# A change to a kernel

A Trainium2 kernel in raw Bass. Each change is traced through the code before it is run; then its result is given, and at the end why.

## The inputs

From the reference program:

~~~python
D_MODEL = 1024
BATCH = 1
SEQ = 256
DEPTH = 2
N_META = 16
LEAD = 128
PAD = LEAD - N_META
Q_BLOCK = 128
CHUNK = 64
EPS = 1e-6
NEG_INF = -1e30
MLA_HEADS = 8
MLA_Q_LORA = 256
MLA_KV_LORA = 128
MLA_NOPE = 64
MLA_ROPE = 32
MLA_V = 64
MLA_QK = MLA_NOPE + MLA_ROPE
MLA_VW = MLA_HEADS * MLA_V
ROPE_THETA = 10000.0
GLA_HEADS = 4
GLA_DK = 64
GLA_DV = 128
GLA_KW = GLA_HEADS * GLA_DK
GLA_VW = GLA_HEADS * GLA_DV
GLA_GATE_RANK = 16
GLA_GATE_NORM = 16.0
HGRN_HEADS = 4
HGRN_DK = 128
HGRN_DV = 128
HGRN_KW = HGRN_HEADS * HGRN_DK
HGRN_VW = HGRN_HEADS * HGRN_DV
N_BRANCH = 3
IN_SPLITS = (MLA_Q_LORA, MLA_KV_LORA, MLA_ROPE, GLA_KW, GLA_KW, GLA_VW, GLA_GATE_RANK, GLA_VW, HGRN_KW, HGRN_KW, HGRN_VW, HGRN_VW, N_BRANCH * D_MODEL)
IN_COLS = sum(IN_SPLITS)
D_FF = 2816
N_EXPERTS = 8
TOP_K = 2
D_EXPERT = 3584
MOE_BLOCK = 128
N_DENSE = (DEPTH + 1) // 2
N_MOE = DEPTH // 2
kernel_name = 'hybrid_mla_gla_hgrn2_moe_block'
~~~

The reference program's inputs, by name, type and shape:

~~~text
x: float32 [1, 256, 1024]
meta_tokens: float32 [16, 1024]
attn_norm: float32 [2, 1024]
w_in: float32 [2, 1024, 7088]
mla_cq_norm: float32 [2, 256]
w_mla_uq: float32 [2, 256, 768]
mla_ckv_norm: float32 [2, 128]
w_mla_ukv: float32 [2, 128, 1024]
mla_q_norm: float32 [2, 96]
mla_k_norm: float32 [2, 96]
w_gla_g2: float32 [2, 16, 256]
b_gla_g: float32 [2, 256]
gla_o_norm: float32 [2, 128]
hgrn_lower_bounds: float32 [2, 512]
hgrn_o_norm: float32 [2, 128]
w_mla_o: float32 [2, 512, 1024]
w_gla_o: float32 [2, 512, 1024]
w_hgrn_o: float32 [2, 512, 1024]
w_out: float32 [2, 1024, 1024]
ffn_norm: float32 [2, 1024]
w_ff_gate: float32 [1, 1024, 2816]
w_ff_up: float32 [1, 1024, 2816]
w_ff_down: float32 [1, 2816, 1024]
w_router: float32 [1, 1024, 8]
b_router: float32 [1, 8]
w_exp_gate: float32 [1, 8, 1024, 3584]
w_exp_up: float32 [1, 8, 1024, 3584]
w_exp_down: float32 [1, 8, 3584, 1024]
~~~

## The kernel

This version passes the check below. Parts that the changes do not touch are left out, as marked.

~~~python
from contextlib import ExitStack
import concourse.bass as bass
import numpy as np
from concourse import mybir
F32, F32R, I32 = mybir.dt.float32, mybir.dt.float32r, mybir.dt.int32
ALU = mybir.AluOpType
ACT = mybir.ActivationFunctionType
AX = mybir.AxisListType
P = 128
D = 1024
KD = D // P
META = 16
SEQ = 256
T = META + SEQ
DEPTH = 2
EPS = 1e-6
NEG = -1e30
GUARD = 40.0
HEADS, NOPE, ROPE, VDIM = 8, 64, 32, 64
QK = NOPE + ROPE
CH = 64
NCH = 5
LP = NCH * CH
OFF = CH - META
GLA_DK = 64
FF = 2816
NF = FF // P
NE = 8
DE = 3584
SWAP = np.roll(np.arange(ROPE), ROPE // 2)
COL = dict(dq=0, dkv=256, kr=384, gq=416, gk=672, gv=928, gd=1440, r=1456,
           hq=1968, hf=2480, hi=2992, hg=3504, gate=4016)
BLOCKS = ((0, META), (META, P), (META + P, P))
RAW, HI, LOOK, LOOK_LO = 6, 4, 3, 2
MRAW = 14
TWO = 2
SLOTS = MRAW // TWO
AHEAD = 2
ROWS = 32
N_T = 3
HALVES = (2, 3)
CAPS = tuple(ROWS * n for n in HALVES)
CAP = ROWS * N_T
PAIR_CAP = sum(CAPS)
FIRST_T = (0, HALVES[0])
TILES = sum(HALVES)
NQ = P // ROWS
MAX_PAIRS = 8
DQ = D // NQ
STRIPS = ((0, 1024), (1024, 1024), (2048, 1024), (3072, 512))
WIDE = STRIPS[:-1]
BOTH = 2
HALF_P = P // 2
N_DN = DE // P // 2
def expert_order():
    order, ends = [], []
    for s in range(len(WIDE)):
        for which in range(2):
            order += [(s, which, kt) for kt in range(0, KD, 2)]
            ends.append(len(order) - 1)
    order += [(len(WIDE), BOTH, kt) for kt in range(0, KD, 2)]
    ends += [len(order) - 1] * 2
    return order, ends[0::2], ends[1::2]
GATE_UP, GATE_END, UP_END = expert_order()
GU = len(GATE_UP)
ITEM = GU + N_DN
PAIR = 2 * ITEM
SCATTER_AT = 8
GATHER_AT = 12
TURNED_AT = 16
LOOP_SLOT = 16
MORE = (-1, 64, 128, 192, 1e9), (0, 64, 96, 160, 224)
FEW = (1, 1, 1, 1, 0), (1, -1, 1, 1, 1)
MANY = (0, 0, 0, 0, 0), (0, 1, 0, 0, 0)
STEPS = len(FEW[0])
def h_block(f):
    s = min(f // 8, len(WIDE))
    return s, f - 8 * s
def turned_at(s, t, j, tiles):
    return STRIPS[s][0] * tiles // NQ + (t * (4 if s == len(WIDE) else 8) + j) * ROWS
def hidden_row(b):
    s, j = h_block(b)
    if s < len(WIDE):
        q, f = divmod(np.arange(P), ROWS)
        return STRIPS[s][0] + DQ * q + ROWS * j + f
    back, p = divmod(np.arange(P), HALF_P)
    q, f = divmod(p, ROWS)
    return STRIPS[s][0] + DQ * q + P * (1 - back) + ROWS * j + f
PCOL = {}
def param_columns():
    at = 0
    for name, n in (("attn", 8), ("ffn", 8), ("cq", 2), ("ckv", 1), ("qn", 1), ("kn", 1), ("bg", 2),
                    ("glao", 1), ("hgrno", 1), ("lb", 4)):
        PCOL[name] = at
        at += n
    return at
NPAR = param_columns()
def chunk_cols(c):
    if c == 0:
        return slice(OFF, CH), slice(0, META)
    return slice(c * CH, (c + 1) * CH), slice(META + (c - 1) * CH, META + c * CH)
def live(layer, kind):
    return slice(META if layer == DEPTH - 1 and kind in ("gate", "r", "hg", "wo", "wout") else 0, T)
def asks(layer):
    return META if layer == DEPTH - 1 else 0
def layer_jobs(layer):
    def run(kind, *which):
        return [(kind, i) for i in which]
# ... lines 109 to 118 left out
def ff_jobs(layer):
    jobs = []
    for f in range(NF):
        jobs += [("fg", f), ("fu", f)]
    jobs += [("fd", 3 * m + j) for m in range(8) for j in range(3)]
    return [(layer, k, i) for k, i in jobs]
def tile_shape(kind, i):
    if kind == "wo":
        return 4, 256
    if kind == "fd":
        return min(8, NF - 8 * (i % 3)), P
    return KD, P
# ... lines 131 to 157 left out
def mla_steps(layer):
    out = [("ss", 0), ("vm", 0)]
    for h in range(0, HEADS, 2):
        for s in ("qk", "nrm", "sc", "rc", "pt"):
            out += [(s, h), (s, h + 1)]
        out += [("pv", h + 1)]
    return [(layer, s, i) for s, i in out + [("ot", t) for t in range(4)]]
def la_steps(layer, unit):
    if unit == 0:
        at = [("gz", 0, 3), ("scan", 0, 5), ("mul1", 0, 10), ("mul2", 0, 12), ("mul3", 0, 14)]
        vt = 20
    else:
        at = [("pre", 0, 5), ("scan", 0, 6), ("mul1", 0, 9), ("mul2", 0, 11), ("mul3", 0, 12)]
# ... lines 171 to 180 left out
LATE = dict(ss=(0, 1), vm=(1, 0), qk=(0, 1), nrm=(0, 1), sc=(2, 1), rc=(1, 0), pt=(1, 1), pv=(0, 1),
# ... lines 182 to 191 left out
        at = 2 * (g0 + kinds.index(("gd", 0))) + 2
# ... lines 193 to 202 left out
        for unit, first in enumerate((("gd", 0), ("f", 0), ("f", 2))):
# ... lines 204 to 210 left out
        for engine, late in zip(shares, (0, *LATE.get(s[1], (0, 0)))):
            shares[engine].setdefault(slot + late, []).append(s)
    return jobs, shares
def bass_hybrid_trunk(nc, A, out):
    jobs, shares = build_schedule()
    NG = len(jobs)
# ... lines 217 to 228 left out
    def J(layer, kind, i):
        return of_job[place[(layer, kind, i)]]
    def takes(part, s):
        return s[1] in part and (s[1] != "kt" or part is PE_PART or (part is ACT_PART) == (s[0] % 3 == 1))
    PE_PART = {"ss", "vm", "qk", "nrm", "sc", "pt", "pv", "gz", "vt", "kt", "ds", "a", "o", "n"}
    ACT_PART = {"ss", "vm", "qk", "nrm", "sc", "rc", "pt", "ot", "gz", "pre", "scan", "mul1", "mul2", "vt", "kt",
                "o"}
    DVE_PART = {"ss", "qk", "ks", "nrm", "sc", "rc", "pt", "pv", "ot", "gz", "scan", "mul1", "mul2", "mul3", "kt",
# ... lines 237 to 239 left out
    MLA_NAMES = {"ss", "vm", "qk", "ks", "nrm", "sc", "rc", "pt", "pv", "ot"}
    for e, (engine, have) in enumerate(zip(shares, (PE_PART, ACT_PART, DVE_PART))):
# ... lines 242 to 246 left out
    def N(where, name, i, engine):
        return number[(where, name, i)][("pe", "act", "dve").index(engine)]
    ORDER = {1: 0, 2: 1, 0: 2}
    def mixed_by(layer, b, m):
        return 16 * layer + 8 * (ORDER[b] - 1) + m + 1
    def heads_of(unit):
        return 4 if unit % 3 == 0 else 2
    with ExitStack() as ctx:
        def sb(name, shape, dt=F32, c=ctx):
            return c.enter_context(nc.sbuf_tensor(name, shape, dt))
        def sem(name):
            return ctx.enter_context(nc.semaphore(name))
        bank = [ctx.enter_context(nc.psum_tensor(f"bank{i}", [P, 512], F32)) for i in range(8)]
# ... lines 260 to 262 left out
        C = sb("C", [P, A["consts"].shape[1]])
# ... lines 264 to 270 left out
        def gate_of(b, m):
            return (O[:, m // 4, m % 4, :], mixed[:, m, :], gt[:, m, :])[b]
        cc = {}
        at = 0
# ... lines 275 to 285 left out
        UH = sb("UH", [P, KD, T], F32R, mix)
        UL = sb("UL", [P, KD, T], F32R, mix)
        ez = sb("ez", [P, 2, T], c=mix)
        tok = ExitStack()
        OH = sb("OH", [P, 4, T], F32R, tok)
        OL = sb("OL", [P, 4, T], F32R, tok)
        Q, K, G, B, X, QE, KE = (sb(n, [P, 2, LP], c=tok) for n in ("Q", "K", "G", "B", "X", "QE", "KE"))
# ... lines 293 to 295 left out
        VT = sb("VT", [P, 4, T], c=tok)
        V = sb("V", [P, 2, 512], c=tok)
        V0 = sb("V0", [P, 512], c=tok)
        KLT = sb("KLT", [P, 4, 256], c=tok)
        S = sb("S", [P, 4, 4, P], c=tok)
        AT = sb("AT", [P, 2, 3 * P], c=tok)
        AT_RT = sb("AT_RT", [P, 2, T], c=tok)
        turn = AT_RT[CH:P]
        ob = sb("ob", [P, 2, 384], c=tok)
        rl = sb("rl", [P, 2, 8], c=tok)
        O = sb("O", [P, 2, 4, T], c=tok)
# ... lines 307 to 323 left out
        OT = sb("OT", [P, 4, T], c=tok)
        tok.close()
        dense = ExitStack()
        HH = sb("HH", [P, NF, T], F32R, dense)
        HL = sb("HL", [P, NF, T], F32R, dense)
        XH = sb("XH", [P, KD, T], F32R, dense)
        XL = sb("XL", [P, KD, T], F32R, dense)
        dense.close()
        mix.close()
        turned_hs = sb("turned_hs", [P, DE * CAP // P])
        xt = sb("xt", [P, TILES, KD, ROWS])
        utok = sb("utok", [P, 2, D])
        acc = sb("acc", [P, 2, D])
        sg = sb("sg", [P, N_T * DQ])
        hs = sb("hs", [P, N_T * DQ])
        ysb = sb("ysb", [P, TILES, DQ])
        turned_w = sb("turned_w", [P, TILES, SEQ])
# ... lines 341 to 358 left out
        MC = sb("MC", [P, A["moe_consts"].shape[1]])
        mc = {}
        at = 0
# ... lines 362 to 365 left out
        slot_rows = nc.dram_tensor("slot_rows", (P, 8), F32, kind="Internal").ap()
# ... lines 367 to 390 left out
        u_whole, u_hi, u_split = sem("u_whole"), sem("u_hi"), sem("u_split")
        utok_made, acc_loaded = sem("utok_made"), sem("acc_loaded")
        logits_ready, router_diff, router_exp = sem("logits_ready"), sem("router_diff"), sem("router_exp")
        chosen, ranked, items_ready = sem("chosen"), sem("ranked"), sem("items_ready")
        count_ready, ranks_read = sem("count_ready"), sem("ranks_read")
        w_made, slots_made, slots_stored, slots_landed = (
            sem("w_made"), sem("slots_made"), sem("slots_stored"), sem("slots_landed"))
        sel_made, sel_moved, sel_begun = sem("sel_made"), sem("sel_moved"), sem("sel_begun")
        turned_w_made, row_moved, both_made = sem("turned_w_made"), sem("row_moved"), sem("both_made")
        scattered, added, last_scattered, last_added = (
            sem("scattered"), sem("added"), sem("last_scattered"), sem("last_added"))
        x_gathered, x_front, x_back = sem("x_gathered"), sem("x_front"), sem("x_back")
        chunk_done, sg_made, h_made, h_turned = sem("chunk_done"), sem("sg_made"), sem("h_made"), sem("h_turned")
        y_made = sem("y_made")
        out_stored = sem("out_stored")
        class Steps:
            def __init__(self, eng, s):
                self.eng, self.s, self.n = eng, s, 0
            def __call__(self, ins):
                ins.then_inc(self.s, 1)
                self.n += 1
            def wait(self):
                self.eng.wait_ge(self.s, self.n)
        def drained(eng, o):
            eng.wait_ge(bank_free[o % 2], o // 2 + 1)
        def tile_source(layer, kind, i):
            r, c = tile_shape(kind, i)
            return A["w_dense"][place[(layer, kind, i)], :, 0:r * c].rearrange("p (r c) -> p r c", r=r), (r, c)
        def expert_chunk(e, k):
            return A["w_exp"][bass.ds(e, 1), k // TWO, :, :].rearrange("o p c -> (o p) c")
# ... lines 421 to 432 left out
        def squares_of_act(phase, m):
            return KD * phase - KD // 2 + m + 1 if phase else m // 2 + 1
# ... lines 435 to 440 left out
        def _(sp):
            def load_chunk(e, k):
                slot = k // TWO % SLOTS
                sp.dma_start(chunk[slot][:], expert_chunk(e, k)).then_inc(mlanded[slot], 16)
            def first_chunks(g):
                last_wo = J(DEPTH - 1, "wo", 3)
                if g == NG - AHEAD - 1:
                    sp.wait_ge(stream_done, last_wo["part"] + last_wo["parts"])
                    sp.wait_ge(mix_done, 16 * DEPTH)
                    sp.dma_start(MC[:], A["moe_consts"]).then_inc(moe_const, 16)
                if NG - AHEAD - 1 <= g < NG - 1:
                    load_chunk(0, TWO * (g - (NG - AHEAD - 1)))
            for n in range(KD // 2):
                sp.dma_start(hT[:, 2 * n:2 * n + 2, :], A["tokens"][:, 2 * n:2 * n + 2, :]).then_inc(x_landed[n], 16)
            sp.dma_start(par[:], A["params"]).then_inc(par_landed, 16)
            for g, (layer, kind, i) in enumerate(jobs):
                if g == 2:
                    sp.dma_start(C[:, 2 * P:], A["consts"][:, 2 * P:]).then_inc(const_landed, 16)
                if layer == DEPTH - 1 and kind == "r" and i == 0:
                    sp.dma_start(wr[:], A["w_router"][0].rearrange("(k p) e -> p k e", p=P)).then_inc(router_landed, 16)
                    sp.dma_start(brb[:], A["b_router"][0:1, :].broadcast_to([P, NE])).then_inc(router_landed, 16)
                if kind == "gk" and i == 0:
                    if layer:
                        drained(sp, J(layer, "dq", 0)["out"] - 1)
                        drained(sp, J(layer, "dq", 0)["out"] - 2)
                    sp.dma_start(wuq[:], A["w_uq"][layer]).then_inc(small_landed, 16)
                    sp.dma_start(wukv[:], A["w_ukv"][layer]).then_inc(small_landed, 16)
                    sp.dma_start(wg2[:], A["w_gla_g2"][layer]).then_inc(small_landed, 16)
                if g >= RAW:
                    sp.wait_ge(stream_done, of_job[g - RAW]["part"] + of_job[g - RAW]["parts"])
                src, (r, c) = tile_source(layer, kind, i)
                sp.dma_start(raw[g % RAW][:, 0:r * c].rearrange("p (r c) -> p r c", r=r), src).then_inc(landed[g % RAW], 16)
                first_chunks(g)
            for k in range(TWO * AHEAD, MRAW, TWO):
                load_chunk(0, k)
            for k in range(MRAW, ITEM, TWO):
                sp.wait_ge(chunk_done, k - MRAW + TWO)
                load_chunk(0, k)
            sp.wait_ge(items_ready, 1)
            sp.wait_ge(count_ready, 2)
            n_before = sp.value_load(nit_i[0:1, 1:2], min_val=0, max_val=MAX_PAIRS - 1)
            with nc.Fori(0, n_before, engines=bass.OrderedEngineSet([sp.engine]), hint_back_edge=True) as i:
                e = sp.value_load(it_i[0:1, bass.ds(i * 2 + 1, 1)], min_val=0, max_val=NE - 1)
                for k in range(0, ITEM, TWO):
                    sp.wait_ge(chunk_done, i * PAIR + (ITEM + k - MRAW + TWO))
                    load_chunk(e, k)
                e = sp.value_load(it_i[0:1, bass.ds(i * 2 + 2, 1)], min_val=0, max_val=NE - 1)
                for k in range(0, ITEM, TWO):
                    sp.wait_ge(chunk_done, i * PAIR + (PAIR + k - MRAW + TWO))
                    load_chunk(e, k)
            e = sp.value_load(it_i[0:1, bass.ds(n_before * 2 + 1, 1)], min_val=0, max_val=NE - 1)
            for k in range(0, ITEM, TWO):
                sp.wait_ge(chunk_done, n_before * PAIR + (ITEM + k - MRAW + TWO))
                load_chunk(e, k)
            for b in range(2):
                sp.wait_ge(last_added, b + 1)
                sp.dma_start(out[0, b * P:(b + 1) * P, :], acc[:, b, :]).then_inc(out_stored, 16)
            sp.wait_ge(out_stored, 32)
        @block.gpsimd
        def _(pool):
            for g, (layer, kind, i) in enumerate(jobs):
                if g in squares_at and squares_at[g][1]:
                    phase, m = squares_at[g]
                    pool.wait_ge(norm_sq, squares_of_act(phase, m))
                    if m > 1:
                        pool.wait_ge(sq_added, (KD - 2) * (phase - 1) + m - 1)
                    pool.tensor_tensor(gt[:, 0, :], gt[:, 0, :], gt[:, m, :], ALU.add).then_inc(sq_added, 1)
                if kind == "wo" and ORDER[i // 4] == 1:
                    for half in range(2):
                        b, m = i // 4, 2 * (i % 4) + half
                        o = J(layer, kind, i)["out"] + half
                        drained(pool, o)
                        drained(pool, J(layer, "wo", 4 + i % 4)["out"] + half)
                        c = live(layer, kind)
                        pool.tensor_tensor(mixed[:, m, c], mixed[:, m, c], gate_of(b, m)[:, c], ALU.add).then_inc(mix_done, 1)
            pool.wait_ge(norm_r, len(norm_before) + 2)
            pool.memset(ysb[:], 0.0).then_inc(y_made, 1)
            pool.memset(turned_w[:], 0.0).then_inc(turned_w_made, 1)
            pool.wait_ge(slots_made, 1)
            pool.wait_ge(w_made, 1)
            pool.dma_start(slot_rows, slot_w[:].rearrange("p w n b -> p (w n b)")).then_inc(slots_stored, 16)
            pool.wait_ge(slots_stored, 16)
            pool.dma_start(token_slots[:].rearrange("p q w n b -> p (q w n b)"),
                           slot_rows.rearrange("(o q) c -> o (q c)", o=1).broadcast_to([P, 8 * P])
                           ).then_inc(slots_landed, 16)
        @block.scalar
        def _(act):
            st = Steps(act, act_step)
            A_ = nc.scalar.activation
            def split_hi(g):
                layer, kind, i = jobs[g]
                n = tile_source(layer, kind, i)[1]
                n = n[0] * n[1]
                act.wait_ge(landed[g % RAW], 16 * (g // RAW + 1))
                if g >= HI:
                    act.wait_ge(stream_done, of_job[g - HI]["part"] + of_job[g - HI]["parts"])
                A_(hi[g % HI][:, 0:n], raw[g % RAW][:, 0:n], ACT.Copy).then_inc(hi_made, 1)
            def square(phase, m):
                if phase == 0:
                    act.wait_ge(x_landed[m // 2], 16)
                else:
                    drained(act, norm_after[phase] + m)
                A_(gt[:, m, :], hT[:, m, :], ACT.Square).then_inc(norm_sq, 1)
            def raw_hi(m):
                drained(act, norm_after[1] + m)
                A_(XH[:, m, :], hT[:, m, :], ACT.Copy,
                   scale=par[:, 0, PCOL["ffn"] + m:PCOL["ffn"] + m + 1]).then_inc(x_hi, 1)
            def root(phase):
                act.wait_ge(norm_sum, phase + 1)
                st(A_(rr[:], bank[2][:, 0:T], ACT.Ln, bias=eps[:, 0:1], scale=1.0 / D))
                st.wait()
                A_(rr[:], rr[:], ACT.Exp, scale=-0.5).then_inc(norm_r, 1)
            def norm(phase):
                if phase:
                    square(phase, KD - 1)
                root(phase)
                for k in range(KD):
                    act.wait_ge(u_whole, KD * whole_before[phase] + k + 1)
                    A_(UH[:, k, :], mixed[:, k, :], ACT.Copy).then_inc(u_hi, 1)
            def sigmoid(x, ps, made, read):
                A_(x, ps, ACT.Relu, bias=guard[:, 0:1]).then_inc(read[0], 1)
                act.wait_ge(*read)
                st(A_(x, x, ACT.Exp, bias=guard[:, 0:1], scale=-1.0))
                st.wait()
                st(A_(x, x, ACT.Ln, bias=1.0))
                st.wait()
                A_(x, x, ACT.Exp, scale=-1.0).then_inc(made, 1)
            def evacuate(g):
# ... lines 569 to 581 left out
                elif kind == "gq":
                    A_(Q[:, i, OFF:LP], ps, ACT.Copy, scale=GLA_DK ** -0.5).then_inc(free, 1)
                elif kind == "gd":
                    st(A_(gdT[:], ps[0:16], ACT.Copy))
                    A_(kr_sq, ps[NOPE:QK], ACT.Square).then_inc(kr_read, 1)
                elif kind == "v":
                    A_(VT[:, i if i < 4 else (i - 4) % 2, :], ps, ACT.Copy).then_inc(free, 1)
                elif kind == "f":
                    sigmoid(X[:, i % 2, OFF:LP], ps, f_sig, (free, o // 2 + 1))
# ... lines 591 to 605 left out
            def mixture_hi(g):
                layer, kind, i = jobs[g]
                if kind == "wo" and ORDER[i // 4] == 2:
                    for m in (2 * i, 2 * i + 1):
                        act.wait_ge(mix_done, mixed_by(layer, 0, m))
                        c = live(layer, kind)
                        A_(UH[:, m, c], mixed[:, m, c], ACT.Copy).then_inc(mixed_hi, 1)
            def mla(layer, name, i):
                p = i % 2
# ... lines 615 to 622 left out
                elif name == "vm":
                    st(A_(vtok[:, 0, :], bank[4][:], ACT.Copy))
                    st(A_(vtok[:, 1, :], bank[5][:], ACT.Copy))
                    st(A_(rope_sum[:, 0:T], bank[3][:, 0:T], ACT.Copy))
                    A_(vtok[:, 2, :], bank[2][:], ACT.Copy).then_inc(mla_act, 1)
                elif name == "qk":
                    if i >= 2:
# ... lines 630 to 664 left out
                elif name == "pt":
                    A_(ptf[:, p, :], Mb[:, 0:384], ACT.Copy).then_inc(mla_act, 1)
                elif name == "ot":
                    act.wait_ge(mla_dve, N(layer, "pv", 2 * i + 1, "dve"))
                    act.wait_ge(stream_done, J(layer, "wo", 11)["part"] + 2)
                    A_(OH[:, i, asks(layer):], OT[:, i, asks(layer):], ACT.Copy).then_inc(mla_act, 1)
            def la(unit, name, i):
                scale = 1.0 / 16 if unit % 3 == 0 else 1.0
                layer = unit // 3
                L = bank[6 + i % 2]
# ... lines 675 to 697 left out
                elif name == "vt":
                    act.wait_ge(la_psum, N(unit, name, i, "pe"))
                    w = heads_of(unit) * P
                    if i == 0:
                        A_(V0[:, 0:w], L[:, 0:w], ACT.Copy).then_inc(la_act, 1)
                    else:
                        A_(V[:, i - 1, 0:w], L[:, 0:w], ACT.Copy).then_inc(la_act, 1)
                elif name == "kt":
                    act.wait_ge(la_psum, N(unit, name, i, "pe"))
                    if i == 0:
                        st(A_(KLT[0:META, 0, :], L[0:META, 0:256], ACT.Copy))
                        st(A_(KLT[0:CH, 1, :], L[0:CH, 256:512], ACT.Copy))
                        A_(KLT[CH:P, 2, :], L[CH:P, 256:512], ACT.Copy).then_inc(la_act, 1)
                    else:
                        A_(KLT[0:CH, 3, :], L[0:CH, 0:256], ACT.Copy).then_inc(la_act, 1)
                elif name == "o":
                    act.wait_ge(la_psum, N(unit, name, i, "pe"))
# ... lines 715 to 770 left out
            for half in range(2):
                act.wait_ge(turned_h, half + 1)
                A_(acc[:, 0, half * 512:(half + 1) * 512], bank[2 + half][:], ACT.Copy).then_inc(acc_loaded, 1)
            act.sem_inc(sg_made, 1)
            act.wait_ge(x_gathered, 1)
            A_(xt[:, 0:HALVES[0], 0:4, :], bank[4][:, 0:4 * CAPS[0]].rearrange("p (k t r) -> p t k r", k=4, r=ROWS),
               ACT.Copy).then_inc(x_front, 1)
            for half in range(2):
                act.wait_ge(turned_h, half + 3)
                A_(acc[:, 1, half * 512:(half + 1) * 512], bank[6 + half][:], ACT.Copy).then_inc(acc_loaded, 1)
            act.wait_ge(count_ready, 2)
            n_pairs = act.value_load(nit_i[0:1, 0:1], min_val=1, max_val=MAX_PAIRS)
            act.preload_act_table_set("silu_and_others")
            with nc.Fori(0, n_pairs, engines=bass.OrderedEngineSet([act.engine]), hint_back_edge=True) as i:
                for h, tiles in enumerate(HALVES):
                    t0 = FIRST_T[h]
                    for k in range(ITEM):
                        if h == 0 and k in (GATHER_AT, GU):
# ... lines 789 to 791 left out
                            A_(xt[:, a:b, 0:4, :], bank[6][:, 0:4 * ROWS * (b - a)].rearrange(
                                "p (k t r) -> p t k r", k=4, r=ROWS), ACT.Copy).then_inc(x_front, 1)
                        if k in GATE_END:
                            s_ = GATE_END.index(k)
                            n, p0 = (HALF_P, HALF_P) if s_ == len(WIDE) else (P, 0)
                            act.wait_ge(chunk_done, i * PAIR + (h * ITEM + k + 1))
                            act.wait_ge(h_made, i * (2 * len(STRIPS)) + (h * len(STRIPS) + s_ + 1))
                            ins = A_(sg[p0:P, 0:2 * DQ], bank[0][0:n, 0:2 * DQ], ACT.Silu)
                            if tiles == 3:
                                ins = A_(sg[p0:P, 2 * DQ:3 * DQ], bank[1][0:n, 0:DQ], ACT.Silu)
                            ins.then_inc(sg_made, 1)
                        if k == ITEM - 1:
                            act.wait_ge(chunk_done, i * PAIR + (h * ITEM + ITEM))
                            act.wait_ge(scattered, i + 1)
                            for t in range(tiles):
                                ins = A_(ysb[:, t0 + t, :], bank[4 + t // 2][:, t % 2 * DQ:(t % 2 + 1) * DQ], ACT.Copy)
                            ins.then_inc(y_made, 1)
        @block.vector
        def _(dve):
            st = Steps(dve, dve_step)
            E = nc.vector
            TT, TS, STT, CP = E.tensor_tensor, E.tensor_scalar, E.scalar_tensor_tensor, E.tensor_copy
            def split_lo(g):
                layer, kind, i = jobs[g]
                n = tile_source(layer, kind, i)[1]
                n = n[0] * n[1]
                dve.wait_ge(hi_made, g + 1)
                TT(lo[g % RAW][:, 0:n], raw[g % RAW][:, 0:n], hi[g % HI][:, 0:n].bitcast(F32),
                   ALU.subtract).then_inc(lo_made, 1)
            def norm(phase, gain):
                dve.wait_ge(norm_r, phase + 1)
                for k in range(KD + 2):
                    if k < KD:
                        STT(mixed[:, k, :], hT[:, k, :], gain[:, k:k + 1], rr[:], ALU.mult, ALU.mult).then_inc(u_whole, 1)
                    if k >= 2:
                        m = k - 2
                        dve.wait_ge(u_hi, KD * whole_before[phase] + m + 1)
                        TT(UL[:, m, :], mixed[:, m, :], UH[:, m, :].bitcast(F32), ALU.subtract).then_inc(u_ready, 1)
            def polish(roots):
                for r, a, x, n in roots:
                    st(STT(a, r, -0.5 / n, r, ALU.mult, ALU.mult))
                st.wait()
                for r, a, x, n in roots:
                    st(STT(a, x, EPS * n, a, ALU.add, ALU.mult))
                st.wait()
                for r, a, x, n in roots:
                    st(STT(r, a, 1.5, r, ALU.add, ALU.mult))
                st.wait()
            def zero_pads():
                for t in (Q, K, G):
                    st(E.memset(t[:, :, 0:OFF], 0.0))
                st(E.memset(AT[:], 0.0))
                st(E.memset(KLT[:], 0.0))
                st(E.memset(ptm[:], 0.0))
                st(E.memset(rl[:], 0.0))
                st(E.memset(ob[:, :, 256:384], 0.0))
                st(E.memset(pr[:, :, 416:416 + P], 0.0))
# ... lines 849 to 926 left out
            def raw_lo(m):
                dve.wait_ge(x_hi, m + 1)
                STT(XL[:, m, :], hT[:, m, :], par[:, 0, PCOL["ffn"] + m:PCOL["ffn"] + m + 1],
                    XH[:, m, :].bitcast(F32), ALU.mult, ALU.subtract).then_inc(x_ready, 1)
# ... lines 931 to 1045 left out
            def la(unit, name, i):
                layer, u = divmod(unit, 3)
                L = bank[6 + i % 2]
# ... lines 1049 to 1195 left out
            R = lambda n: rt[:, n, :, :]
# ... lines 1197 to 1200 left out
            def pick_first(which, values, eq, sel):
                st(E.tensor_reduce(top[:, :, which:which + 1], values, AX.X, ALU.max))
                st.wait()
                st(TT(eq, values, top[:, :, which:which + 1].broadcast_to([P, 2, NE]), ALU.is_equal))
                st.wait()
                for b in range(2):
                    st(E.tensor_tensor_scan(tmp[:, b, :], eq[:, b, :], eq[:, b, :], 0.0, ALU.add, ALU.bypass))
                st.wait()
                st(STT(sel, tmp, 1.0, eq, ALU.is_equal, ALU.mult))
                st.wait()
# ... lines 1211 to 1278 left out
            st.wait()
            TS(it_i[:], first, float(NE - 1), None, ALU.min).then_inc(items_ready, 1)
            st(TT(start, end, nb, ALU.subtract))
            st(TS(moved, surplus, float(PAIR_CAP), float(-CAPS[0]), ALU.mult, ALU.add))
# ... lines 1283 to 1327 left out
            with nc.Fori(0, n_pairs, engines=bass.OrderedEngineSet([dve.engine]), hint_back_edge=True) as i:
                for h, tiles in enumerate(HALVES):
                    for k in range(ITEM):
                        if h == 0 and k == SCATTER_AT:
                            dve.wait_ge(x_gathered, i * 4 + 2)
                            for n in range(2):
# ... lines 1334 to 1338 left out
                                ins.then_inc(sel_begun, 1)
                                dve.wait_ge(sel_begun, i * 2 + (n + 1))
                                for b in range(2):
                                    ins = STT(sel[1 - n][:, b, :], iota[:, 0:w], slot[:, 1, b:b + 1], sel_one[:, b, 0:w],
                                              ALU.is_equal, ALU.add)
                                ins.then_inc(sel_made, 1)
                                dve.wait_ge(sel_made, i * 2 + (n + 2))
                            dve.wait_ge(added, i + 1)
                            dve.wait_ge(scattered, i + 1)
                            for q in range(NQ):
                                a = acc[:, :, q * DQ:(q + 1) * DQ]
                                ins = TT(a, a, bank[4 + q][:].rearrange("p (b c) -> p b c", b=2), ALU.add)
                            ins.then_inc(added, 1)
                        if h == 0 and k in (GATHER_AT, GU):
                            n = int(k == GU)
                            dve.wait_ge(x_gathered, i * 4 + (2 * n + 4))
                            a, b = (FIRST_T[1], TILES) if n == 0 else (0, FIRST_T[1])
                            CP(xt[:, a:b, 4:8, :], bank[7][:, 0:4 * ROWS * (b - a)].rearrange(
                                "p (k t r) -> p t k r", k=4, r=ROWS)).then_inc(x_back, 1)
                        if h == 1 and k == 2:
                            dve.wait_ge(slots_landed, 16)
                            dve.wait_ge(scattered, i + 1)
                            TS(row_of[:, 0:TILES], row_of[:, 0:TILES], float(PAIR_CAP), None, ALU.add).then_inc(row_moved, 1)
                            dve.wait_ge(row_moved, i + 1)
                            for t in range(TILES):
# ... lines 1364 to 1368 left out
                            dve.wait_ge(both_made, i + 1)
                            TT(turned_w[:], both_w[:, :, 0, :], both_w[:, :, 1, :], ALU.add).then_inc(turned_w_made, 1)
                        if k in UP_END:
                            s_ = UP_END.index(k)
                            w = tiles * STRIPS[s_][1] // NQ
                            done = 2 * len(STRIPS)
                            dve.wait_ge(sg_made, i * done + (h * len(STRIPS) + s_ + 2))
                            dve.wait_ge(chunk_done, i * PAIR + (h * ITEM + k + 1))
                            dve.wait_ge(h_turned, i * done + (h * len(STRIPS) + s_ + 1))
                            if s_ < len(WIDE):
                                ins = TT(hs[:, 0:2 * DQ], sg[:, 0:2 * DQ], bank[2][:, 0:2 * DQ], ALU.mult)
                                if tiles == 3:
                                    ins = TT(hs[:, 2 * DQ:3 * DQ], sg[:, 2 * DQ:3 * DQ], bank[3][:, 0:DQ], ALU.mult)
                            else:
                                for n in range(2):
                                    to = hs[HALF_P * (1 - n):HALF_P * (2 - n), 0:w].rearrange("p (t c) -> p t c", t=tiles)
                                    g_ = sg[HALF_P:P, 0:tiles * DQ].rearrange("p (t n c) -> p t n c", t=tiles, n=2)[:, :, n, :]
                                    for t0, t1, b_ in ((0, 2, 0), (2, 3, 1))[:tiles - 1]:
                                        up = bank[b_][HALF_P:P, 0:(t1 - t0) * DQ].rearrange("p (t n c) -> p t n c",
                                                                                            t=t1 - t0, n=2)[:, :, n, :]
                                        ins = TT(to[:, t0:t1, :], g_[:, t0:t1, :], up, ALU.mult)
                            ins.then_inc(h_made, 1)
                            dve.wait_ge(h_made, i * done + (h * len(STRIPS) + s_ + 2))
                            at = turned_at(s_, 0, 0, tiles)
                            E.transpose(turned_hs[:, at:at + w], hs[:, 0:w]).then_inc(h_turned, 1)
            dve.wait_ge(added, n_pairs + 1)
            for b in range(2):
                dve.wait_ge(last_scattered, b + 1)
                for q in range(NQ):
                    a = acc[:, b, q * DQ:(q + 1) * DQ]
                    ins = TT(a, a, bank[4 * b + q][:, b * DQ:(b + 1) * DQ], ALU.add)
                ins.then_inc(last_added, 1)
        @block.tensor
        def _(pe):
            MM, TR = pe.matmul, pe.transpose
            def norm(phase):
                for k in range(1, KD, 2) if phase == 0 else (KD - 2, KD - 1):
                    ins = sum_squares(phase, k)
                ins.then_inc(norm_sum, 1)
            def sum_squares(phase, m):
                if phase and m < KD - 1:
                    pe.wait_ge(sq_added, (KD - 2) * phase)
                    return MM(bank[2][:, 0:T], ones, gt[:, 0, :], start=True, stop=False)
                if phase == 0:
                    pe.wait_ge(pair_added, m // 2 + 1)
                else:
                    pe.wait_ge(norm_sq, squares_of_act(phase, m))
                return MM(bank[2][:, 0:T], ones, gt[:, m, :], start=phase == 0 and m == 1, stop=m == KD - 1)
            def product(ps, g, k, row, xh_, xl_, first, last, c0=0):
                h, l = hi[g % HI][:, c0:c0 + P], lo[g % RAW][:, c0:c0 + P]
                MM(ps, h, xh_, start=first, stop=False)
                MM(ps, h, xl_, start=False, stop=False)
                return MM(ps, l, xh_, start=False, stop=last)
# ... lines 1422 to 1465 left out
            def mla(layer, name, i):
# ... lines 1467 to 1493 left out
                elif name == "nrm":
# ... lines 1495 to 1497 left out
                    M = Ma if p else Mb
# ... lines 1499 to 1532 left out
            def la(unit, name, i):
                layer, u = divmod(unit, 3)
                L = bank[6 + i % 2]
# ... lines 1536 to 1615 left out
            def keep_busy(n):
                for _ in range(n):
                    MM(bank[3][:, 0:T], ez[:, 0, 0:P], ez[:, 0, :], start=True, stop=True)
# ... lines 1619 to 1624 left out
            def logits(k):
                pe.wait_ge(u_whole, KD * whole_before[len(norm_before) + 1] + k + 1)
                for b in range(2):
                    ins = MM(bank[4 + b][:, 0:NE], mixed[:, k, META + b * P:META + (b + 1) * P], wr[:, k, :],
                             start=k == 0, stop=k == KD - 1)
                return ins
# ... lines 1631 to 1658 left out
            logits(7).then_inc(logits_ready, 1)
            def turn_tokens(src, first, b, done):
                for half in range(2):
                    for k in range(4):
                        ins = TR(bank[first + half][:, k * P:(k + 1) * P],
                                 src[:, 4 * half + k, META + b * P:META + (b + 1) * P], ident)
                    ins.then_inc(done, 1)
# ... lines 1666 to 1674 left out
            for c0, last_w in ((8, tri), (16, ones)):
                MM(bank[5][:, c0:c0 + 8], ones, cs[:, 0, :], start=True, stop=False)
                ins = MM(bank[5][:, c0:c0 + 8], last_w, cs[:, 1, :], start=False, stop=True)
            ins.then_inc(ranked, 1)
            def gather(bank0, h):
                cap = CAPS[h]
                for half in range(2):
                    for k in range(4):
                        for b in range(2):
                            c0 = (4 * half + k) * P
                            ins = MM(bank[bank0 + half][:, k * cap:(k + 1) * cap], utok[:, b, c0:c0 + P],
                                     sel[h][:, b, :], start=b == 0, stop=b == 1)
                    ins.then_inc(x_gathered, 1)
            def scatter(bank0, b, tiles):
                for t in tiles:
                    for q in range(NQ):
                        rows = slice(q * ROWS, (q + 1) * ROWS)
                        ins = MM(bank[bank0 + q][:, b * DQ:(b + 1) * DQ], turned_w[rows, t, b * P:(b + 1) * P],
                                 ysb[rows, t, :], start=t == 0, stop=t == TILES - 1)
                return ins
            pe.wait_ge(utok_made, 4)
            for _ in range(3):
                MM(bank[0][:, 0:T], ident, C[:, 0:T], start=True, stop=True)
            pe.wait_ge(sel_made, 1)
            pe.wait_ge(ranks_read, 1)
            gather(4, 0)
            pe.wait_ge(count_ready, 2)
            n_pairs = pe.value_load(nit_i[0:1, 0:1], min_val=1, max_val=MAX_PAIRS)
            turn_tokens(hT, 6, 1, turned_h)
            with nc.Fori(0, n_pairs, engines=bass.OrderedEngineSet([pe.engine]), hint_back_edge=True,
                         head_slot={pe.engine: LOOP_SLOT}) as i:
                for h, tiles in enumerate(HALVES):
                    done = 2 * len(STRIPS)
                    for k in range(ITEM):
                        kk = h * ITEM + k
                        if h == 0 and k == SCATTER_AT:
                            pe.wait_ge(acc_loaded, 4)
                            pe.wait_ge(turned_w_made, i + 1)
                            pe.wait_ge(y_made, i * 2 + 1)
                            pe.wait_ge(x_back, i * 2 + 1)
                            for b in range(2):
                                ins = scatter(4, b, range(TILES))
                            ins.then_inc(scattered, 1)
                        if h == 0 and k in (GATHER_AT, GU):
                            n = int(k == GU)
                            pe.wait_ge(sel_made, i * 2 + (n + 2))
                            if n == 0:
                                pe.wait_ge(added, i + 2)
                            else:
                                pe.wait_ge(x_front, i * 2 + 2)
                                pe.wait_ge(x_back, i * 2 + 2)
                            gather(6, 1 - n)
# ... lines 1727 to 1731 left out
                        if k < GU:
# ... lines 1733 to 1739 left out
                            if kt0 == 0:
                                pe.wait_ge(h_made if which == 1 else sg_made, i * done + (h * len(STRIPS) + s_ + 1))
                            for r in range(2):
                                for t in range(tiles):
                                    for q in range(NQ):
                                        ins = MM(bank[b_ + t // 2][q * ROWS:(q + 1) * ROWS, t % 2 * DQ:(t % 2 + 1) * DQ],
                                                 xt[:, FIRST_T[h] + t, kt0 + r, :],
                                                 w_[:, (r * NQ + q) * DQ:(r * NQ + q + 1) * DQ],
                                                 start=kt0 + r == 0 and t % 2 == 0, stop=kt0 + r == KD - 1,
                                                 skip_group_check=t < 2)
                        else:
                            d = k - GU
                            for r in range(2):
                                f = 2 * d + r
                                s_, j = h_block(f)
                                if j == 0:
                                    pe.wait_ge(h_turned, i * done + (h * len(STRIPS) + s_ + 2))
                                for t in range(tiles):
                                    at = turned_at(s_, t, j, tiles)
                                    for q in range(NQ):
                                        ins = MM(bank[4 + t // 2][q * ROWS:(q + 1) * ROWS, t % 2 * DQ:(t % 2 + 1) * DQ],
                                                 turned_hs[:, at:at + ROWS],
                                                 w_[:, (r * NQ + q) * DQ:(r * NQ + q + 1) * DQ],
                                                 start=f == 0 and t % 2 == 0, stop=f == DE // P - 1,
                                                 skip_group_check=t < 2)
                        ins.then_inc(chunk_done, 1)
            pe.wait_ge(turned_w_made, n_pairs + 1)
            pe.wait_ge(x_front, n_pairs * 2 + 1)
            pe.wait_ge(x_back, n_pairs * 2 + 1)
            scatter(0, 0, range(HALVES[0]))
            pe.wait_ge(y_made, n_pairs * 2 + 1)
            scatter(0, 0, range(HALVES[0], TILES)).then_inc(last_scattered, 1)
            scatter(4, 1, range(TILES)).then_inc(last_scattered, 1)
CONSTS = [("ident", P), ("ones", P), ("cos", T), ("smask", 432), ("cmask", P),
          ("reset", LP), ("pair", P)]
MOE_CONSTS = [("iota", P), ("tri", P), ("more", STEPS * NE), ("sizes", 2 * STEPS * NE), ("twice", NE),
              ("items", NE), ("rows", 8)]
def constants():
    c = {n: np.zeros((P, w), np.float32) for n, w in CONSTS}
    p = np.arange(P)
    c["ident"][p, p] = 1
    c["ones"][:] = 1
# ... lines 1782 to 1794 left out
    first = np.arange(NE) > 0
    table = lambda rows: np.tile(np.stack([np.asarray(r, np.float32)[first.astype(int)] for r in zip(*rows)]).reshape(1, -1),
                                 (P, 1))
    m = dict(iota=np.tile(p[None, :], (P, 1)), tri=p[:, None] < p[None, :], more=table(MORE),
             sizes=np.concatenate([table(FEW), table(MANY)], 1), twice=np.tile(2 * np.arange(NE)[None, :], (P, 1)),
             items=np.tile(np.arange(NE)[None, :], (P, 1)), rows=np.zeros((P, 8)))
# ... lines 1801 to 1803 left out
WEIGHTS = ["w_gla_g2", "w_router", "b_router"]
# ... lines 1805 to 1818 left out
    ins = {n: np.ascontiguousarray(a[n]) for n in WEIGHTS + []}
# ... lines 1820 to 1846 left out
def kernel(**inputs):
    import concourse.bacc as _bacc
    from concourse.bass_utils import run_bass_kernel_spmd as _run
    nc = _bacc.Bacc("TRN2", target_bir_lowering=False, num_devices=1)
    arrays = {f"in_{n}": a for n, a in lay_out(inputs).items()}
    A = {n[3:]: nc.dram_tensor(n, a.shape, mybir.dt.from_np(a.dtype), kind="ExternalInput").ap()
         for n, a in arrays.items()}
    out = nc.dram_tensor("out", (1, SEQ, D), F32, kind="ExternalOutput").ap()
    bass_hybrid_trunk(nc, A, out)
    return _run(nc, [arrays], core_ids=[0]).results[0]["out"]
~~~

## The check

Each version is built for the chip and then run in the instruction-level simulator with its race detector on. The run must end, and the outputs must be finite and agree with the reference within bounds. A version can fail by a data race, a semaphore race, a deadlock, NaN or inf, wrong values, a read of memory that it has not written, or a refusal by the build. The simulator fills memory that was never written with NaN and refuses most reads of bytes that still belong to an earlier tile.

## Change 1, to the kernel above

~~~diff
--- before.py
+++ after.py
@@ -397,8 +397,8 @@
             sem("w_made"), sem("slots_made"), sem("slots_stored"), sem("slots_landed"))
         sel_made, sel_moved, sel_begun = sem("sel_made"), sem("sel_moved"), sem("sel_begun")
         turned_w_made, row_moved, both_made = sem("turned_w_made"), sem("row_moved"), sem("both_made")
-        scattered, added, last_scattered, last_added = (
-            sem("scattered"), sem("added"), sem("last_scattered"), sem("last_added"))
+        four_done, scattered, added, last_scattered, last_added = (
+            sem("four_done"), sem("scattered"), sem("added"), sem("last_scattered"), sem("last_added"))
         x_gathered, x_front, x_back = sem("x_gathered"), sem("x_front"), sem("x_back")
         chunk_done, sg_made, h_made, h_turned = sem("chunk_done"), sem("sg_made"), sem("h_made"), sem("h_turned")
         y_made = sem("y_made")
@@ -803,8 +803,9 @@
                         if k == ITEM - 1:
                             act.wait_ge(chunk_done, i * PAIR + (h * ITEM + ITEM))
                             act.wait_ge(scattered, i + 1)
-                            for t in range(tiles):
-                                ins = A_(ysb[:, t0 + t, :], bank[4 + t // 2][:, t % 2 * DQ:(t % 2 + 1) * DQ], ACT.Copy)
+                            ins = A_(ysb[:, t0:t0 + 2, :].rearrange("p t c -> p (t c)"), bank[4][:], ACT.Copy)
+                            if tiles == 3:
+                                ins = A_(ysb[:, t0 + 2, :], bank[5][:, 0:DQ], ACT.Copy)
                             ins.then_inc(y_made, 1)
         @block.vector
         def _(dve):
@@ -1345,9 +1346,10 @@
                                 dve.wait_ge(sel_made, i * 2 + (n + 2))
                             dve.wait_ge(added, i + 1)
                             dve.wait_ge(scattered, i + 1)
-                            for q in range(NQ):
-                                a = acc[:, :, q * DQ:(q + 1) * DQ]
-                                ins = TT(a, a, bank[4 + q][:].rearrange("p (b c) -> p b c", b=2), ALU.add)
+                            for b in range(2):
+                                for d in range(2):
+                                    a = acc[:, b, d * 512:(d + 1) * 512]
+                                    ins = TT(a, a, bank[4 + 2 * b + d][:], ALU.add)
                             ins.then_inc(added, 1)
                         if h == 0 and k in (GATHER_AT, GU):
                             n = int(k == GU)
@@ -1394,9 +1396,9 @@
             dve.wait_ge(added, n_pairs + 1)
             for b in range(2):
                 dve.wait_ge(last_scattered, b + 1)
-                for q in range(NQ):
-                    a = acc[:, b, q * DQ:(q + 1) * DQ]
-                    ins = TT(a, a, bank[4 * b + q][:, b * DQ:(b + 1) * DQ], ALU.add)
+                for d in range(2):
+                    a = acc[:, b, d * 512:(d + 1) * 512]
+                    ins = TT(a, a, bank[2 * b + d][:], ALU.add)
                 ins.then_inc(last_added, 1)
         @block.tensor
         def _(pe):
@@ -1685,12 +1687,22 @@
                             ins = MM(bank[bank0 + half][:, k * cap:(k + 1) * cap], utok[:, b, c0:c0 + P],
                                      sel[h][:, b, :], start=b == 0, stop=b == 1)
                     ins.then_inc(x_gathered, 1)
-            def scatter(bank0, b, tiles):
-                for t in tiles:
-                    for q in range(NQ):
-                        rows = slice(q * ROWS, (q + 1) * ROWS)
-                        ins = MM(bank[bank0 + q][:, b * DQ:(b + 1) * DQ], turned_w[rows, t, b * P:(b + 1) * P],
-                                 ysb[rows, t, :], start=t == 0, stop=t == TILES - 1)
+            def two_tiles(bank0, t0, turn, first=False):
+                for g in range(NQ):
+                    t, d = divmod(g, 2)
+                    b = (t + turn) % 2
+                    rows = slice(g * ROWS, (g + 1) * ROWS)
+                    ins = MM(bank[bank0 + 2 * b + d][:], turned_w[rows, t0 + t, b * P:(b + 1) * P],
+                             ysb[rows, t0:t0 + 2, :].rearrange("p t c -> p (t c)"),
+                             start=first, stop=False, skip_group_check=True)
+                return ins
+            def third_tile(bank0, turn):
+                for q in range(NQ):
+                    d, b = q // 2, (q + turn) % 2
+                    rows = slice(q * ROWS, (q + 1) * ROWS)
+                    ins = MM(bank[bank0 + 2 * b + d][:, q % 2 * DQ:(q % 2 + 1) * DQ],
+                             turned_w[rows, TILES - 1, b * P:(b + 1) * P], ysb[rows, TILES - 1, :],
+                             start=False, stop=turn == 1, skip_group_check=True)
                 return ins
             pe.wait_ge(utok_made, 4)
             for _ in range(3):
@@ -1712,9 +1724,16 @@
                             pe.wait_ge(turned_w_made, i + 1)
                             pe.wait_ge(y_made, i * 2 + 1)
                             pe.wait_ge(x_back, i * 2 + 1)
-                            for b in range(2):
-                                ins = scatter(4, b, range(TILES))
-                            ins.then_inc(scattered, 1)
+                            two_tiles(4, 0, 0, first=True).then_inc(four_done, 1)
+                            pe.wait_ge(four_done, i * 4 + 1)
+                            two_tiles(4, 0, 1)
+                            two_tiles(4, FIRST_T[1], 1).then_inc(four_done, 1)
+                            pe.wait_ge(four_done, i * 4 + 2)
+                            two_tiles(4, FIRST_T[1], 0).then_inc(four_done, 1)
+                            pe.wait_ge(four_done, i * 4 + 3)
+                            third_tile(4, 0).then_inc(four_done, 1)
+                            pe.wait_ge(four_done, i * 4 + 4)
+                            third_tile(4, 1).then_inc(scattered, 1)
                         if h == 0 and k in (GATHER_AT, GU):
                             n = int(k == GU)
                             pe.wait_ge(sel_made, i * 2 + (n + 2))
@@ -1754,22 +1773,33 @@
                                 s_, j = h_block(f)
                                 if j == 0:
                                     pe.wait_ge(h_turned, i * done + (h * len(STRIPS) + s_ + 2))
-                                for t in range(tiles):
+                                for g in range(NQ):
+                                    t, c = divmod(g, 2)
                                     at = turned_at(s_, t, j, tiles)
+                                    ins = MM(bank[4][g * ROWS:(g + 1) * ROWS, :], turned_hs[:, at:at + ROWS],
+                                             w_[:, (2 * r + c) * 512:(2 * r + c + 1) * 512],
+                                             start=f == 0, stop=f == DE // P - 1)
+                                if tiles == 3:
+                                    at = turned_at(s_, 2, j, tiles)
                                     for q in range(NQ):
-                                        ins = MM(bank[4 + t // 2][q * ROWS:(q + 1) * ROWS, t % 2 * DQ:(t % 2 + 1) * DQ],
-                                                 turned_hs[:, at:at + ROWS],
+                                        ins = MM(bank[5][q * ROWS:(q + 1) * ROWS, 0:DQ], turned_hs[:, at:at + ROWS],
                                                  w_[:, (r * NQ + q) * DQ:(r * NQ + q + 1) * DQ],
-                                                 start=f == 0 and t % 2 == 0, stop=f == DE // P - 1,
-                                                 skip_group_check=t < 2)
+                                                 start=f == 0, stop=f == DE // P - 1)
                         ins.then_inc(chunk_done, 1)
             pe.wait_ge(turned_w_made, n_pairs + 1)
             pe.wait_ge(x_front, n_pairs * 2 + 1)
             pe.wait_ge(x_back, n_pairs * 2 + 1)
-            scatter(0, 0, range(HALVES[0]))
+            two_tiles(0, 0, 0, first=True).then_inc(four_done, 1)
+            pe.wait_ge(four_done, n_pairs * 4 + 1)
+            two_tiles(0, 0, 1)
             pe.wait_ge(y_made, n_pairs * 2 + 1)
-            scatter(0, 0, range(HALVES[0], TILES)).then_inc(last_scattered, 1)
-            scatter(4, 1, range(TILES)).then_inc(last_scattered, 1)
+            two_tiles(0, FIRST_T[1], 1).then_inc(four_done, 1)
+            pe.wait_ge(four_done, n_pairs * 4 + 2)
+            two_tiles(0, FIRST_T[1], 0).then_inc(four_done, 1)
+            pe.wait_ge(four_done, n_pairs * 4 + 3)
+            third_tile(0, 0).then_inc(four_done, 1)
+            pe.wait_ge(four_done, n_pairs * 4 + 4)
+            third_tile(0, 1).then_inc(last_scattered, 2)
 CONSTS = [("ident", P), ("ones", P), ("cos", T), ("smask", 432), ("cmask", P),
           ("reset", LP), ("pair", P)]
 MOE_CONSTS = [("iota", P), ("tri", P), ("more", STEPS * NE), ("sizes", 2 * STEPS * NE), ("twice", NE),
~~~

### Trace

1. The hunks in order.
- Hunk 1 adds the semaphore `four_done`.
- Hunk 2 (ScalarE): one copy of all of `bank[4]` into `ysb[:, t0:t0+2, :]`, plus `bank[5][:, 0:DQ]` into `ysb[:, t0+2, :]` for three tiles.
- Hunk 3 (VectorE, loop): `acc[:, b, d*512:...]` adds `bank[4+2b+d]`.
- Hunk 4 (VectorE, tail): the same from `bank[2b+d]`.
- Hunk 5 (TensorE): `scatter` becomes `two_tiles` and `third_tile`.
- Hunk 6: the in-loop scatter, banks 4 to 7, with `four_done` waits.
- Hunk 7: down matmuls write 512 columns of `bank[4]` per quadrant and 256 of `bank[5]`; the tail scatter uses banks 0 to 3 and ends with `then_inc(last_scattered, 2)`.

2. Numbers. DQ = 256, NQ = 4, TILES = 5, FIRST_T = (0, 2), GU = 28, N_DN = 14, ITEM = 42.

3. Down projection: does the new layout hold the same products? Before, `w_` columns `(r*4+q)*256` gave output columns q*256. Now `(2r+c)*512` equals `(r*4+2c)*256`, so the slice spans quarters 2c and 2c+1, output columns c*512 to c*512+511. Quadrant g of `bank[4]` holds tile `g//2`, column half `g%2`. Shapes: stationary [128, 32], moving [128, 512], output [32, 512] fp32, exactly 2 KiB. The Trainium skill, "PSUM — Partial Sum Buffer", states that a first matmul clears written-bits over the bank only in the quadrants it writes; each g has its own quadrant and `start=f == 0`, so the four groups leave each other intact. `bank[5]` keeps the old quarter layout for tile 2.

4. Evacuation. `ysb[:, t0:t0+2, :]` flattens to 512 contiguous elements, matching `bank[4][:]`. All four quadrants and 512 columns were written in step 3. h=0 fills slots 0 and 1; h=1 fills slots 2, 3 and 4. Both copies follow `act.wait_ge(chunk_done, i*PAIR + h*ITEM + ITEM)` and `act.wait_ge(scattered, i + 1)`, and `y_made` rides on the last one: values 2 and 3 on trip 0 after the memset's 1.

5. `two_tiles`: is each product routed to its bank? Group g reads `ysb[rows g, t0:t0+2]`, which is tile t0+g//2, half d = g%2, against `turned_w[rows g, t0+t, b block]`, into bank `2b+d`. Turn 0: g0 to g3 go to banks +0, +1, +2, +3 (tile t0 with b=0, tile t0+1 with b=1). Turn 1: +2, +3, +0, +1. Together each tile meets both token blocks and both halves. This needs `turned_w` to be equal in the two quadrants that read a given tile. The old `scatter` used `turned_w[rows q, t, ...]` against the same 32 rows of tile t in every quadrant q and gave right values, so the four copies already agree. The lines that build `both_w` are left out.

6. `third_tile`. Quadrant q holds columns q*256; the target is bank `2b + q//2`, columns `(q%2)*256`, which is acc column `(q//2)*512 + (q%2)*256 = q*256`. Turn 0: q0 to q3 go to +0, +2, +1, +3. Turn 1: +2, +0, +3, +1. The VectorE adds of hunks 3 and 4 read bank `2b+d` into `acc[:, b, d*512...]`, which agrees.

7. Written-bits. `first=True` only on `two_tiles(.,0,0)`, whose four matmuls each cover a full bank on 128 partitions. Every later matmul adds. Each bank receives tiles 0 to 4 once: bank +0 gets tile 0, tile 1, tile 3 (t0=2, turn 1, g2), tile 2 (turn 0, g0), then tile 4 in two column halves.

8. Row tiles into one bank. The same page states that different row tiles must not write one bank at once, and that software must order them. Row group to bank, per call: A (0,0): 0,1,2,3. B (0,1): 2,3,0,1. C (2,1): 2,3,0,1. D (2,0): 0,1,2,3. E: 0,2,1,3. F: 2,0,3,1. Within a call the four banks differ. Is any change of mapping unguarded? A to B: `wait_ge(four_done, i*4+1)`. B to C has no wait, but each bank stays with the same row group. C to D, D to E, E to F each have a wait on an increment attached to the last matmul; the Trainium skill, "TensorE: Matmul & The Clock Gate", states that matmuls start and end in program order, so the increment on C's last matmul covers B also.

9. Neighbours. The tail's call A writes banks 0 to 3 with 32-row tiles directly after the last down chunk, which writes banks 4 and 5: no shared bank. In the loop, call A follows a gate or up chunk aimed at lower banks (`b_` is set in lines left out), and F is followed by such a chunk. Later TensorE writes to banks 6 and 7 stand behind `pe.wait_ge(added, i + 2)`, which VectorE raises only after `scattered`; the down writes to banks 4 and 5 come after that wait.

10. `four_done` counts. Trip 0: increments to 1, 2, 3, 4, each waited at once. Trip 3: 13 to 16, waits `12+1` to `12+4`. Tail with n_pairs = 8: start 32, waits 33 to 36. Each wait follows its only possible increment, with none other in flight.

11. Tail readers of banks 0 to 3. The old tail put block 0 in banks 0 to 3 at the same point, but only columns 0 to 255; the new one writes all 512. Are the other engines finished? The last down chunks sit behind `pe.wait_ge(h_turned, ...)` for the last strip, raised after `h_made`, which follows `sg_made`; all ScalarE and VectorE reads of banks 0 to 3 precede it. The tail no longer writes banks 4 to 7, so ScalarE's last read of banks 4 and 5 meets no writer.

12. `ysb` in the tail. A and B read slots 0 and 1 before `pe.wait_ge(y_made, n_pairs*2+1)`. Is the h=0 copy ordered before them? ScalarE issues it before its h=1 Silu instructions, whose `sg_made` reaches TensorE through `h_made` and `h_turned`; the PSUM page gives the ScalarE queue as strict FIFO. C to F read slots 2 to 4 after the `y_made` wait. On trip 0, `ysb` and `turned_w` hold the memset zeros, waited through `y_made` and `turned_w_made`.

13. `last_scattered` jumps from 0 to 2 in one increment; VectorE waits for 1, then 2. One increment alone can meet either wait, and it fires after all banks are complete. The wait for 1 names a value the semaphore never holds, and the increment of 2 departs from the customary 1 for compute engines; how the detector treats either, the Trainium skill does not say. This remains a residual risk.

14. Forecast. Routing, written-bits and counts agree. The riskiest new access is different row tiles accumulating into one bank, closed by the `pe.wait_ge(four_done, ...)` lines and by the shared mapping of B and C. The jump of `last_scattered` is the remaining doubt, possible only. The version should pass.

Verdict before the run: it passes the check (chance of passing: 77 in 100).

### Result

The version passed the check.

## Why change 1 passed

A near version failed with a data race:

~~~text
PsumBankConflict: PSUM bank conflict (core 0): PE WRITE(bank6) and the earlier PE WRITE(bank6) both use PSUM bank 6, partitions 0-31, and nothing orders them: the earlier instruction is PE instruction #6067 and engine PE is only synchronized with PE instructions through #5936. PSUM collision: two Tensor Engine matmuls from different row tiles (stationary operands at SBUF partitions 64 and 0, tiling mode 32x128) write the same PSUM bank quadrant (partitions 0-127 and 0-127) without ordering. The PE array runs different row tiles of one tiling mode concurrently; on trn2 this is NRT error 1004 (PSUM_COLLISION) at 4 or more fp32 columns per matmul and silently wrong sums at 1-2 columns.
[cut]
~~~

From that version to this one (the hunks that bear on the fault; one other is left out):

~~~diff
--- before.py
+++ after.py
@@ -1688,23 +1688,20 @@
                                      sel[h][:, b, :], start=b == 0, stop=b == 1)
                     ins.then_inc(x_gathered, 1)
-            def scatter_two(bank0, t0):
-                first = t0 == 0
-                for turn in range(2):
-                    for g in range(NQ):
-                        t, d = divmod(g, 2)
-                        b = t if turn == 0 else 1 - t
-                        rows = slice(g * ROWS, (g + 1) * ROWS)
-                        ins = MM(bank[bank0 + 2 * b + d][:], turned_w[rows, t0 + t, b * P:(b + 1) * P],
-                                 ysb[rows, t0:t0 + 2, :].rearrange("p t c -> p (t c)"),
-                                 start=first and turn == 0, stop=False, skip_group_check=True)
+            def two_tiles(bank0, t0, turn, first=False):
+                for g in range(NQ):
+                    t, d = divmod(g, 2)
+                    b = (t + turn) % 2
+                    rows = slice(g * ROWS, (g + 1) * ROWS)
+                    ins = MM(bank[bank0 + 2 * b + d][:], turned_w[rows, t0 + t, b * P:(b + 1) * P],
+                             ysb[rows, t0:t0 + 2, :].rearrange("p t c -> p (t c)"),
+                             start=first, stop=False, skip_group_check=True)
                 return ins
-            def scatter_third(bank0):
-                for turn in range(2):
-                    for q in range(NQ):
-                        d, b = q // 2, (q + turn) % 2
-                        rows = slice(q * ROWS, (q + 1) * ROWS)
-                        ins = MM(bank[bank0 + 2 * b + d][:, q % 2 * DQ:(q % 2 + 1) * DQ],
-                                 turned_w[rows, TILES - 1, b * P:(b + 1) * P], ysb[rows, TILES - 1, :],
-                                 start=False, stop=turn == 1, skip_group_check=True)
+            def third_tile(bank0, turn):
+                for q in range(NQ):
+                    d, b = q // 2, (q + turn) % 2
+                    rows = slice(q * ROWS, (q + 1) * ROWS)
+                    ins = MM(bank[bank0 + 2 * b + d][:, q % 2 * DQ:(q % 2 + 1) * DQ],
+                             turned_w[rows, TILES - 1, b * P:(b + 1) * P], ysb[rows, TILES - 1, :],
+                             start=False, stop=turn == 1, skip_group_check=True)
                 return ins
             pe.wait_ge(utok_made, 4)
@@ -1728,7 +1725,14 @@
                             pe.wait_ge(y_made, i * 2 + 1)
                             pe.wait_ge(x_back, i * 2 + 1)
-                            for t in FIRST_T:
-                                scatter_two(4, t)
-                            scatter_third(4).then_inc(scattered, 1)
+                            two_tiles(4, 0, 0, first=True).then_inc(four_done, 1)
+                            pe.wait_ge(four_done, i * 4 + 1)
+                            two_tiles(4, 0, 1)
+                            two_tiles(4, FIRST_T[1], 1).then_inc(four_done, 1)
+                            pe.wait_ge(four_done, i * 4 + 2)
+                            two_tiles(4, FIRST_T[1], 0).then_inc(four_done, 1)
+                            pe.wait_ge(four_done, i * 4 + 3)
+                            third_tile(4, 0).then_inc(four_done, 1)
+                            pe.wait_ge(four_done, i * 4 + 4)
+                            third_tile(4, 1).then_inc(scattered, 1)
                         if h == 0 and k in (GATHER_AT, GU):
                             n = int(k == GU)
@@ -1786,8 +1790,15 @@
             pe.wait_ge(x_front, n_pairs * 2 + 1)
             pe.wait_ge(x_back, n_pairs * 2 + 1)
-            scatter_two(0, 0)
+            two_tiles(0, 0, 0, first=True).then_inc(four_done, 1)
+            pe.wait_ge(four_done, n_pairs * 4 + 1)
+            two_tiles(0, 0, 1)
             pe.wait_ge(y_made, n_pairs * 2 + 1)
-            scatter_two(0, FIRST_T[1])
-            scatter_third(0).then_inc(last_scattered, 2)
+            two_tiles(0, FIRST_T[1], 1).then_inc(four_done, 1)
+            pe.wait_ge(four_done, n_pairs * 4 + 2)
+            two_tiles(0, FIRST_T[1], 0).then_inc(four_done, 1)
+            pe.wait_ge(four_done, n_pairs * 4 + 3)
+            third_tile(0, 0).then_inc(four_done, 1)
+            pe.wait_ge(four_done, n_pairs * 4 + 4)
+            third_tile(0, 1).then_inc(last_scattered, 2)
 CONSTS = [("ident", P), ("ones", P), ("cos", T), ("smask", 432), ("cmask", P),
           ("reset", LP), ("pair", P)]
~~~

The weakest place is the new scatter, where four 32-row tiles take turns accumulating into the same four banks. The deciding rule is in the Trainium skill, "PSUM — Partial Sum Buffer": different row tiles must not write one bank at once, and software must order them. The message states the same rule.

In the near version, `scatter_two(4, 0)` ran both turns back to back. On turn 0, `g = 2` (partition 64, `b = 1`, `d = 0`) writes `bank[4 + 2]`. On turn 1, `g = 0` (partition 0, `b = 1`) writes bank 6 again. This matches the message's bank 6 and partitions 64 and 0, so it is likely the pair #6067 belongs to. The tail uses banks 0 to 3 only.

This version puts `then_inc(four_done, 1)` on the last matmul of turn 0 and `pe.wait_ge(four_done, i * 4 + 1)` before `two_tiles(4, 0, 1)`. Three more waits guard each later change of mapping, and the tail repeats all four. The unguarded step to `two_tiles(4, FIRST_T[1], 1)` keeps turn 1, so every bank keeps its row tile. The original `scatter` needed no such wait: row tile `q` always wrote `bank[bank0 + q]`. A run on the chip: not run.

The trace in hindsight. Step 8 decided it: its table of row group to bank, and the `four_done` wait at each change of mapping, cover the conflict the near version met. 

Step 5 inferred the four equal quadrants of `turned_w` from the old `scatter`, since the `both_w` lines are left out; step 9 rested on the left-out `b_`. The pass settles both for the check. It also settles step 13 for the check: `then_inc(last_scattered, 2)` with waits for 1 and 2 was accepted. The Trainium skill's "Trainium Kernel Development and Optimization" gives compute increments as 1, so that point stays open for the chip.

To carry over. When a change lets 32-row matmuls from different partition groups accumulate into shared PSUM banks, tabulate row tile against bank for each run of matmuls.
